# A change to a kernel

A Trainium2 kernel in raw Bass. Each change is traced through the code before it is run; then its result is given, and at the end why.

## The inputs

From the reference program:

~~~python
D_MODEL = 1024
BATCH = 1
SEQ = 256
DEPTH = 1
D_MIX = D_MODEL
D_LRU = D_MIX // 2
D_ATTN = D_MIX - D_LRU
N_LRU_BLOCKS = 8
LRU_BLOCK = D_LRU // N_LRU_BLOCKS
CONV_WIDTH = 4
LRU_C = 8.0
N_HEADS = 8
HEAD_DIM = D_ATTN // N_HEADS
MOBA_BLOCK = 256
MOBA_TOPK = 3
Q_CHUNK = 32
REL_BUCKETS = 32
REL_MAX_DIST = 128
N_GROUPS = 4
EXPERTS_PER_GROUP = 8
N_EXPERTS = N_GROUPS * EXPERTS_PER_GROUP
EXPERT_TOPK = 2
D_EXPERT = 256
MOE_ROWS = 128
LN_EPS = 1e-5
DEEPNORM_ALPHA = (2.0 * DEPTH) ** 0.25
DEEPNORM_BETA = (8.0 * DEPTH) ** -0.25
N_MOD = 6
D_IN_PROJ = 2 * D_LRU + 3 * D_ATTN
DEPTH_2 = 4
N_MIXERS = 3
N_SUB = 3
NORM_EPS = 1e-6
D_FF = 2816
MACARON_W = 0.5
N_A = (DEPTH_2 + 2) // 3
N_B = (DEPTH_2 + 1) // 3
N_C = DEPTH_2 // 3
N_A_VRES = max(N_A - 1, 0)
RW_HEAD = 64
RW_HEADS = D_MODEL // RW_HEAD
RW_DECAY_LORA = max(32, int(round(1.8 * D_MODEL ** 0.5 / 32)) * 32)
RW_AAA_LORA = max(32, int(round(1.8 * D_MODEL ** 0.5 / 32)) * 32)
RW_GN_EPS = 64e-5
MB_GROUPS = 8
def setup_inputs(seed=0):
    out = dict(first_inputs(seed))
    for name, value in second_inputs(seed + 1).items():
        if name != "x":
            out[name + "_2"] = value
    return out
def setup_inputs(seed=0):
    import zlib
    import numpy as np
    out = dict(_drawn_inputs(seed))
    spreads = {}
    factors = {'b_ada': 3.141,
     'conv_b': 7.651,
     'w_gate_a': 2.778,
     'b_gate_a': 8.0,
     'b_gate_x': 8.0,
     'norm_lru_g': 8.0,
     'norm_attn_g': 8.0,
     'b_router_group': 8.0,
     'b_router_expert': 26.595,
     'rw_w1_2': 8.0,
     'rw_w2_2': 8.0,
     'rw_a0_2': 6.151,
     'rw_k_k_2': 3.685,
     'rw_k_a_2': 3.339,
     'rw_ln_w_2': 5.434,
     'rw_ln_b_2': 8.0,
     'rw_v0_2': 64.0,
     'rw_v1_2': 21.52,
     'mb_conv_b_2': 7.457,
     'mb_D_2': 3.614,
     'mb_norm_g_2': 4.056,
     'sw_q_norm_2': 8.0,
     'sw_k_norm_2': 8.0,
     'sw_sinks_2': 64.0,
     'rw_v2_2': 8.0}
    for name, (base, spread) in spreads.items():
        noise = np.random.default_rng([zlib.crc32(name.encode()), seed]).standard_normal(out[name].shape)
        drawn = base * np.exp(spread * noise) if base else spread * noise
        out[name] = jnp.asarray(drawn.astype(out[name].dtype))
    for name, factor in factors.items():
        out[name] = (out[name] * factor).astype(out[name].dtype)
    return out
~~~

## The kernel

This version passes the check below. Parts that the changes do not touch are left out, as marked.

~~~python
from contextlib import ExitStack
import numpy as np
import concourse.bass as bass
from concourse import mybir
P = 128
SEQ = 256
D = 1024
KC = D // P
D_LRU, D_ATTN = 512, 512
HEADS_A, HEAD = 8, 64
REL_BUCKETS, REL_MAX_DIST = 32, 128
N_GROUPS, PER_GROUP = 4, 8
N_EXPERTS = N_GROUPS * PER_GROUP
D_EXPERT = 256
WINDOWS = N_GROUPS + 1
DEPTH_2, N_SUB = 4, 3
D_FF = 2816
GLU = 256
LN_EPS, NORM_EPS, GN_EPS = 1e-5, 1e-6, 64e-5
ALPHA = 2.0 ** 0.25
# ... lines 21 to 26 stand in the diff
LEVELS = 6
HALF = P // 2
F32 = mybir.dt.float32
ALU = mybir.AluOpType
ACT = mybir.ActivationFunctionType
AX = mybir.AxisListType.X
# ... lines 33 to 40 left out
def rows_padded(w):
    out = np.zeros((P, w.shape[1]), w.dtype)
    out[:w.shape[0]] = w
    return out
def glu_unit(wa, wb, wo):
    down = wo.reshape(2, P, D).transpose(1, 0, 2).reshape(P, 2 * D)
    return np.concatenate(columns_of_blocks(wa) + columns_of_blocks(wb) + [down], axis=1)
def expert_unit(w1, w3, w2):
# ... lines 49 to 54 stand in the diff
        for j in range(0, cols, P):
            plan.append(((name, j // P), k // P * min(P, cols - j)))
    blocks("w_in", D, 2 * D_LRU + 2 * D_ATTN)
    plan += [(("w_v", j), 2 * D) for j in range(2)]
    plan += [(("gate_a", 0), D_LRU), (("gate_x", 0), D_LRU)]
    blocks("w_out", D, D)
# ... lines 61 to 64 left out
    for i in range(DEPTH_2):
        for j in range(D_FF // GLU):
            plan.append(((f"ffn{i}0", j), UNIT))
        if i % 3 == 0:
# ... lines 69 to 76 left out
            blocks(f"a1{n}", D, 64)
            plan.append(((f"w2{n}", 0), D))
            plan.append(((f"a2{n}", 0), D))
            blocks(f"g1{n}", D, 160)
            plan.append(((f"g2{n}", 0), D))
            plan.append(((f"g2{n}", 1), D))
# ... lines 83 to 89 stand in the diff
            plan.append((("sw_v", 0), 2 * D))
            blocks("sw_o", D, D)
        plan.append(("unit", 0))
        for j in range(D_FF // GLU):
            plan.append(((f"ffn{i}1", j), UNIT))
    return plan
def place_weights(plan=None):
    place, fill, last = {}, [], {}
    full = True
    for key, n in plan or weight_plan():
# ... lines 100 to 111 left out
    rows, at = [], 0
    for u in range(len(fill)):
        rows.append(None if u in repeated else at)
        at += u not in repeated
    return rows, at
def weight_arrays(inp):
    out = {}
    def blocks(name, w):
        for j, a in enumerate(columns_of_blocks(w)):
            out[(name, j)] = a
# ... lines 122 to 126 left out
    for key in ("gate_a", "gate_x"):
# ... lines 128 to 143 left out
    for n in range(2):
# ... lines 145 to 147 left out
        for name, up, down in (("w", "rw_w1_2", "rw_w2_2"), ("a", "rw_a1_2", "rw_a2_2"), ("g", "rw_g1_2", "rw_g2_2")):
            blocks(f"{name}1{n}", inp[up][n])
            for j in range(0, inp[down].shape[1], P):
                w = inp[down][n, j:j + P]
                if name == "a":
                    w = np.concatenate([np.zeros_like(w), w])
# ... lines 154 to 160 stand in the diff
    k = qkv[:, q_end:k_end]
    crossed = k.reshape(D, 2, 2, HEAD)[:, :, ::-1].reshape(D, SW_KV * HEAD)
    blocks("sw_qk", np.concatenate([qkv[:, :q_end], k, crossed], axis=1))
    out[("sw_v", 0)] = columns_of_blocks(qkv[:, k_end:], 2 * P)[0]
    blocks("sw_o", inp["sw_w_o_2"][0])
    return out
# ... lines 167 to 179 left out
    place, at = {}, 0
# ... lines 181 to 188 left out
        at, n = place[name]
# ... lines 190 to 214 left out
    at, n = place["router_b"]
# ... lines 216 to 222 left out
    place, at = {}, 0
# ... lines 224 to 227 left out
def const_array():
# ... lines 229 to 231 left out
        at, n = place[name]
# ... lines 233 to 237 left out
    row, col = i[:, None] % HALF, np.arange(HALF)[None, :]
# ... lines 239 to 268 left out
        self.sem = nc.semaphore(name).__enter__()
        self.before = 0
        self.made = 0
    def count(self, n):
        self.made += n
        return n
    def at(self, k):
        return self.before + k
class Core:
    def __init__(self, nc, stream, cols_dram, consts_dram, place, fill):
        self.nc, self.stream, self.place, self.fill = nc, stream, place, fill
        self.cols_dram, self.consts_dram = cols_dram, consts_dram
        self.rows, _ = stream_rows(place, fill)
# ... lines 282 to 284 left out
        at = nc.sbuf_base
# ... lines 286 to 288 left out
        at = nc.sbuf_base
        self.bufs = sb("bufs", [P, 10, 2048])
# ... lines 291 to 295 left out
        at = nc.sbuf_base
# ... lines 297 to 300 left out
        self.mod = sb("mod", [P, 9 * KC])
# ... lines 302 to 305 left out
        self.by_token = sb("by_token", [P, 8])
        self.zeros = nc.alloc_sbuf_tensor("zeros_split", [P, 4 * P], mybir.dt.float32r)
        self.rstd = sb("rstd", [P, SEQ])
        self.small = sb("small", [P, 704])
        self.state = sb("state", [P, 2, 512])
        self.narrow = self.state[:, 0, :].rearrange("p (b t) -> p b t", b=2)
        self.psum = nc.alloc_psum_tensor("banks", [P, 8, 512], F32)
# ... lines 313 to 323 left out
    def const(self, name):
        at, n = const_plan()[0][name]
        return self.consts[:, at:at + n]
    def load_const(self, sync, name, dst):
        at, n = const_plan()[0][name]
        s = self.event("constant_loaded")
        sync.dma_start(dst, self.consts_dram[:, at:at + n]).then_inc(s.sem, s.count(16))
        sync.wait_ge(s.sem, s.made)
    def col(self, name):
        at, n = column_plan()[0][name]
        return self.cols[:, at:at + n]
    def event(self, name):
        if name not in self.names:
            self.names[name] = Event(self.nc, name)
        return self.names[name]
# ... lines 339 to 342 left out
    def load_ahead(self, sync, upto_key, upto=0, after=None):
        if upto_key:
            upto = min(len(self.fill), self.place[upto_key][0] + SLOTS)
        for u in range(self.loaded_units, upto):
            if u >= SLOTS:
                sync.wait_ge(self.freed.sem, u - SLOTS + 1)
            n = self.fill[u]
            if self.rows[u] is None:
                expert = u - self.place[("moe", N_EXPERTS)][0]
                source = self.stream[bass.ds(self.group_base + expert, 1), :, 0:n].rearrange("a p n -> p (a n)")
            else:
                source = self.stream[self.rows[u], :, 0:n]
            sync.dma_start(self.ring[:, u % SLOTS, 0:n], source)\
                .then_inc(self.loaded[u % SLOTS].sem, self.loaded[u % SLOTS].count(16))
            if after:
                after(u - SLOTS)
        self.loaded_units = max(self.loaded_units, upto)
    def weights(self, pe, key):
        unit, at, n, _ = self.place[key]
        pe.wait_ge(self.loaded[unit % SLOTS].sem, 16 * (unit // SLOTS + 1))
        return self.ring[:, unit % SLOTS, at:at + n]
    def used(self, pe, key, instruction, done=None):
        last_of_unit = self.place[key][3]
        if done:
            instruction.then_inc(done.sem, done.count(1))
            if last_of_unit:
                pe.wait_ge(done.sem, done.made)
                pe.nop().then_inc(self.freed.sem, self.freed.count(1))
        elif last_of_unit:
            instruction.then_inc(self.freed.sem, self.freed.count(1))
    def project(self, pe, key, rhs, out, done=None, kcs=KC, m=P, arrived=None):
# ... lines 374 to 383 left out
    unit, at, n, _ = core.place[key]
# ... lines 385 to 388 left out
def weight_low(core, dve, b, key, slots):
    if b < core.split_early:
        return
    high, low = core.event("w_high"), core.event("w_low")
    unit, at, n, _ = core.place[key]
    dve.wait_ge(high.sem, high.at(b + 1 - core.split_early))
    dve.tensor_tensor(core.ring_split[unit % SLOTS][:, at:at + n], core.ring[:, unit % SLOTS, at:at + n],
                      slots[b % len(slots)].bitcast(F32), ALU.subtract).then_inc(low.sem, low.count(1))
def weight_parts(core, b, key, slots, kcs=KC):
    unit, at, n, _ = core.place[key]
# ... lines 399 to 404 left out
def project_split(core, pe, b, key, slots, x, out, done, kcs=KC):
    low = core.event("w_low")
    w = weight_parts(core, b, key, slots, kcs)
    if b >= core.split_early:
        pe.wait_ge(low.sem, low.at(b + 1 - core.split_early))
    for k in range(kcs):
        last = three_products(pe, out, [part[:, k, :] for part in w], [part[:, k, :] for part in x], k == 0, k == kcs - 1)
    core.used(pe, key, last, done)
def project_first_pair(core, pe, keys, slots, x, bank, arrived, done, kcs=KC, per=1):
    low = core.event("w_low")
# ... lines 415 to 430 left out
def chain(core, eng, name):
    s = core.event(f"{name}_step")
    def link(instruction):
        instruction.then_inc(s.sem, s.count(1))
        eng.wait_ge(s.sem, s.made)
        return instruction
    return link
# ... lines 438 to 456 left out
        self.core, self.c_row = core, core.bufs[:, 3, D:2 * D]
        self.slots = [*b(7), core.bufs[:, 1, D:2 * D], core.bufs[:, 5, D:2 * D], core.state[:].rearrange("p a n -> p (a n)"),
                      *b(4), *b(5), *b(6), *b(7), *b(4), *b(5), *b(8), core.bufs[:, 3, 0:D], *b(9), *b(6)]
# ... lines 460 to 469 left out
        at = 4 * LATER_HALVES[i // 4] + i % 4
# ... lines 471 to 477 left out
        core, part = self.core, slice(at, at + KC)
        return dve.tensor_tensor(core.mod[:, part], core.mod_sums[:, part], core.col("b_ada")[:, part], ALU.add)
def first_ada_stage(core, x_in, cent, squares):
    slots = [core.bufs[:, 4 + 2 * q:6 + 2 * q, :].rearrange("p b n -> p (b n)") for q in range(3)] + [core.ring[:, 2, 0:4 * D]]
    c_row = core.bufs[:, 3, D:2 * D]
    table = core.small[:, 0:HEADS_A]
    rows = [core.bufs[:, 1 + q, :] for q in range(2)]
    buckets = core.bufs[:, 0, 0:2 * SEQ]
    bank = lambda h: core.psum[:, 4 + h % 4, :]
    with core.nc.Block() as block:
# ... lines 488 to 492 left out
        table_ready, buckets_loaded, distances, copied, stored = (
# ... lines 494 to 569 left out
def pair_sums(core, pool, squares, squared, paired, per=1, offset=0, pairs=KC // 2):
# ... lines 571 to 574 left out
def token_sums(core, pe, rows, bank, arrived, summed, n=KC, per=1, first=0):
# ... lines 576 to 582 left out
def paired_sums(core, pe, squares, bank, paired, squared, summed):
    ones = core.const("ones")[:, 0:1]
# ... lines 585 to 596 left out
        last = pe.matmul(core.psum[:, bank, 0:SEQ], core.const("ones"), rows[:, c, :], start=(c == 0), stop=(c == KC - 1))
    last.then_inc(summed.sem, summed.count(1))
def spread_tokens(core, pe, column, bank, spread, at=0):
    for t in range(2):
        last = pe.matmul(core.psum[:, bank, at + t * P:at + (t + 1) * P],
                         core.by_token[:, column + t:column + t + 1].to_broadcast([P, P]), core.const("ident"),
                         start=True, stop=True)
# ... lines 604 to 606 left out
        at = t * heads + 2 * c
        last = pe.matmul(core.psum[:, bank, at:at + 2], rows[:, c, t * P:(t + 1) * P], core.const("heads")[:, 0:P:HEAD], start=True, stop=True)
# ... lines 609 to 616 left out
def root_of_tokens(core, act, turn=0, n=2):
# ... lines 618 to 620 left out
def inverse_root_of_tokens(core, dve, bank, count, eps, turn=0, n=2):
# ... lines 622 to 627 left out
    def __init__(self, core, kind, squares, bank, eps=NORM_EPS, turn=0):
        self.core, self.kind, self.squares, self.bank, self.eps, self.turn = core, kind, squares, bank, eps, turn
# ... lines 630 to 635 left out
        core = self.core
# ... lines 637 to 671 left out
def center_stage(core, cent, squares, gain, shift, dst, mean_bank, pre=None, then=None, next_bank=6, before=None, beside=None):
# ... lines 673 to 675 left out
        after = NextNorm(core, then, squares, next_bank, turn=1) if then else None
# ... lines 677 to 750 left out
def glu_stage(core, key, n, src, residual, ada=None, shift=None, early=0, pre=None, then=None, next_key=None, ahead=None):
    nc = core.nc
    unit0 = core.place[(key, 0)][0]
    work = core.bufs[:, 8, :]
# ... lines 755 to 759 left out
    after = NextNorm(core, then, core.buf(6), 0) if then else None
    next_early = 2 if next_key else 0
    with nc.Block() as block:
        y_done = core.event("glu_down_done")
        u_high, u_low, high, low, piece_used, act_done, h_ready, h_high, h_low = (core.event(s) for s in (
# ... lines 765 to 803 left out
        def _(pe):
# ... lines 805 to 824 left out
            def first_up_products():
                for b in range(2):
                    pe.wait_ge(low.sem, low.at(b + 1))
                for k in range(KC):
                    pe.wait_ge(u_low.sem, u_low.at(k + 1))
# ... lines 830 to 833 left out
                for b in range(2, 4):
                    pe.wait_ge(low.sem, low.at(b + 1))
# ... lines 836 to 838 left out
            def down_products(j, at, last_unit=False):
                pe.wait_ge(h_low.sem, h_low.at(at))
                for f in range(2):
                    slot = (f + 1) % 3 if last_unit else (f + 2) % 3
                    number = 6 * n - 2 + f if last_unit else down_piece(at, f)
                    pe.wait_ge(low.sem, low.at(number + 1))
# ... lines 845 to 865 left out
        def _(act):
# ... lines 867 to 915 left out
            for c in range(KC):
                if shift is not None:
                    apply_shift(core, act, u_split[:, :, 0, :], src, shift, c, u_high)
                else:
                    act.activation(u_split[:, c, 0, :], src[:, c, :], ACT.Copy).then_inc(u_high.sem, u_high.count(1))
# ... lines 921 to 960 left out
        def _(dve):
            def low_part(j, b, number, slot):
                dve.wait_ge(high.sem, high.at(number + 1))
                e = nc.vector.tensor_tensor(w_split[:, slot, 1, :], piece(j, b), w_split[:, slot, 0, :].bitcast(F32), ALU.subtract)
                e.then_inc(low.sem, 1)
# ... lines 966 to 978 left out
            def freed(at):
                dve.wait_ge(low.sem, low.at(at))
# ... lines 981 to 1013 left out
            def u_low_part(c):
                dve.wait_ge(u_high.sem, u_high.at(c + 1))
# ... lines 1016 to 1020 left out
                e.then_inc(u_low.sem, u_low.count(1))
# ... lines 1022 to 1043 left out
            def next_low(b):
                next_unit = core.place[(next_key, 0)][0]
                dve.wait_ge(high.sem, high.at(6 * n + b + 1))
                nc.vector.tensor_tensor(w_split[:, b, 1, :], core.ring[:, next_unit % SLOTS, b * D:(b + 1) * D],
                                        w_split[:, b, 0, :].bitcast(F32), ALU.subtract).then_inc(low.sem, 1)
            def ahead_low(b):
# ... lines 1050 to 1052 left out
                nc.vector.tensor_tensor(core.ring_split[unit % SLOTS][:, at:at + size], core.ring[:, unit % SLOTS, at:at + size],
                                        slot.bitcast(F32), ALU.subtract).then_inc(low.sem, 1)
# ... lines 1055 to 1079 left out
            a_summed.made += n
            b_summed.made += n
            a_copied.made += n
            b_copied.made += n
            h_low.made += n
            step.made += 8 * ranges
# ... lines 1086 to 1099 stand in the diff
    raw_rows = raw[:, 0:4 * (SEQ + 3)].rearrange("p (c t) -> p c t", c=4)
    u = (core.split_buf(0), core.split_buf(9))
    slots, v_slots = core.weight_slots(8), [core.bufs_split[:, 4, :], core.bufs_split[:, 5 + 1, :]]
    keys = [("w_in", j) for j in range(16)]
    with core.nc.Block() as block:
        projected, raw_copied, u_high, u_low, convolved, summed = (
# ... lines 1106 to 1108 left out
        def pair(g):
            return core.psum[:, g, :].rearrange("p (c t) -> p c t", t=SEQ)
        def v_piece(p, low=False):
# ... lines 1112 to 1118 left out
        def _(sync):
            core.load_ahead(sync, None, SLOTS - 1)
            sync.wait_ge(u_low.sem, u_low.at(KC))
# ... lines 1122 to 1138 left out
        def _(act):
# ... lines 1140 to 1155 left out
            for p in range(2):
                unit = core.place[("w_v", p)][0]
                act.wait_ge(core.loaded[unit % SLOTS].sem, 16 * (unit // SLOTS + 1))
                if p == 0:
                    act.wait_ge(convolved.sem, convolved.at(2))
# ... lines 1161 to 1163 left out
        def _(dve):
            link = chain(core, dve, "dve")
            w = core.col("conv_w")
            def convolve(g):
                dve.wait_ge(projected.sem, projected.at(2 * g + 2))
                dve.tensor_copy(raw_rows[:, 2 * g:2 * g + 2, 3:], pair(g)).then_inc(raw_copied.sem, raw_copied.count(1))
# ... lines 1170 to 1179 left out
                last.then_inc(convolved.sem, convolved.count(1))
# ... lines 1181 to 1200 left out
def lru_stage(core, xc, y_act, out, r, i, a, th, u, bias, later):
    lam, s = core.col("lam"), core.small
    neg, pos, e, t, z, sp, c8, nc8 = (s[:, 4 * k:4 * k + 4] for k in range(8))
    with core.nc.Block() as block:
# ... lines 1205 to 1207 left out
        read = core.event("rows_read")
        @block.sync
        def _(sync):
            for t in range(2):
                for h in range(HEADS_A):
                    src = bass.AP(core.scratch.tensor, h * 2 * SEQ + (SEQ - 1) - t * P, [[HEADS_A * 2 * SEQ - 1, P], [1, SEQ]])
                    sync.dma_start(bias[:, h, t, :], src).then_inc(read.sem, read.count(16))
# ... lines 1215 to 1223 left out
        def _(act):
            act.wait_ge(small_in.sem, small_in.at(1))
            act.activation(e, neg, ACT.Exp).then_inc(small_exp.sem, small_exp.count(1))
# ... lines 1227 to 1233 left out
            for c in range(4):
                act.activation(a[:, c, :], r[:, c, :], ACT.Exp, scale=c8[:, c:c + 1])
                act.activation(th[:, c, :], r[:, c, :], ACT.Tanh, scale=nc8[:, c:c + 1]).then_inc(decays.sem, decays.count(1))
# ... lines 1237 to 1261 left out
def attention_stage(core, heads, q, k, v, bias, out, s_buf, p_buf, pt_buf, sinks=None, beside=None):
    scale = HEAD ** -0.5
# ... lines 1264 to 1266 left out
    with core.nc.Block() as block:
        scored, maxed, exped, normed, turned, turned_sb, attended, stored = (
# ... lines 1269 to 1274 left out
        def _(pe):
# ... lines 1276 to 1281 left out
            def turn(h):
                pe.wait_ge(normed.sem, normed.at(h + 1))
                if h >= 2:
                    pe.wait_ge(turned_sb.sem, turned_sb.at(h - 1))
# ... lines 1286 to 1288 left out
                last.then_inc(turned.sem, turned.count(1))
            def attend(h):
                pe.wait_ge(turned_sb.sem, turned_sb.at(h + 1))
# ... lines 1292 to 1308 left out
        def _(dve):
# ... lines 1310 to 1319 left out
            def softmax_out(h):
                dve.wait_ge(exped.sem, exped.at(h + 1))
# ... lines 1322 to 1333 left out
        def _(act):
            def exps(h):
                act.wait_ge(maxed.sem, maxed.at(h + 1))
                if h >= 2:
                    act.wait_ge(turned.sem, turned.at(h - 1))
# ... lines 1339 to 1343 left out
                e.then_inc(exped.sem, exped.count(1))
            def turned_copy(h):
                act.wait_ge(turned.sem, turned.at(h + 1))
                if h >= 2:
                    act.wait_ge(attended.sem, attended.at(h - 1))
                act.activation(pt_buf(h), bank(1, h), ACT.Copy).then_inc(turned_sb.sem, turned_sb.count(1))
# ... lines 1350 to 1363 left out
def first_output_stage(core, merged, residual, pre, later):
    y = core.psum[:, 0:4, :].rearrange("p b (c t) -> p (b c) t", t=SEQ)
    after = NextNorm(core, "mean", None, 6)
    high, low, w_slots = core.split_buf(1), core.split_buf(0), core.weight_slots(2)
    keys = [("w_out", j) for j in range(KC)]
    with core.nc.Block() as block:
        projected = core.event("projected")
        u_high, u_low = core.event("u_high"), core.event("u_low")
# ... lines 1372 to 1414 left out
def output_stage(core, key, n, rows, high, low, slots, residual, pre, next_key=None):
    y = core.psum[:, 0:4, :].rearrange("p b (c t) -> p (b c) t", t=SEQ)
    after = NextNorm(core, "root", core.buf(9), 4)
# ... lines 1418 to 1420 left out
    keys = [(key, j) for j in range(KC)]
    with core.nc.Block() as block:
        projected, w_high, w_low, u_high, u_low = (core.event(s) for s in ("projected", "w_high", "w_low", "u_high", "u_low"))
# ... lines 1424 to 1471 left out
def moe_stage(core, u, residual, gate):
# ... lines 1473 to 1479 left out
    at = 2 * n
# ... lines 1481 to 1509 left out
    turned = lambda j: core.psum[:, 2 + (j + 1) % 2, 0:SEQ]
# ... lines 1511 to 1513 left out
    after = NextNorm(core, "mean", None, 0)
# ... lines 1515 to 1531 left out
    with nc.Block() as block:
# ... lines 1533 to 1537 left out
        u_high, u_low, high, low, piece_used, act_done, h_ready, h_turned, h_high, h_low = (core.event(x) for x in (
# ... lines 1539 to 1552 left out
        def _(pe):
            ident, ones = core.const("ident"), core.const("ones")
# ... lines 1555 to 1560 left out
            def weight(number, j, b, columns):
# ... lines 1562 to 1897 left out
def first_block(core, x_in):
# ... lines 1899 to 1908 left out
    bias = core.buf(8, 2).rearrange("p (h a) t -> p h a t", h=HEADS_A)
    lru_stage(core, xc, y_act, lru_out, core.spare[:].rearrange("p (c t) -> p c t", t=SEQ), core.buf(6)[:, 0:4, :], core.buf(6)[:, 4:8, :],
              core.buf(4)[:, 0:4, :], core.buf(4)[:, 4:8, :], bias, later)
    rows = lambda x, h: x[HEAD * (h % 2):HEAD * (h % 2) + HEAD, h // 2, :]
# ... lines 1913 to 1936 left out
    center_stage(core, core.buf(1), core.buf(2), core.gain, sh2, u, 7, before=shift_sums)
# ... lines 1938 to 1941 left out
    slots, v_high_part = core.weight_slots(8), core.bufs_split[:, 3, :]
    keys = [("sw_qk", j) for j in range(12)]
    with core.nc.Block() as block:
        projected, u_high, u_low, v_high, v_low = (core.event(s) for s in ("projected", "u_high", "u_low", "v_high", "v_low"))
# ... lines 1946 to 1953 left out
        def v_piece(low=False):
# ... lines 1955 to 2044 left out
    rows = lambda x, c, h: x[HEAD * (h % 2):HEAD * (h % 2) + HEAD, c, :]
# ... lines 2046 to 2055 left out
def rwkv_wide_stage(core, n, h, dx, xs, outs, narrow_inputs, shift):
# ... lines 2057 to 2061 left out
    slots = core.weight_slots(8)
    keys = [(f"{name}{n}", j) for name in "rvk" for j in range(KC)]
    B = len(keys)
    narrow = core.narrow[0:32, 0, :]
    with core.nc.Block() as block:
        projected, evacuated, shifted, dx_ready, mixed, x_high, x_low, narrow_sums, narrow_ready, gated = (core.event(s) for s in (
            "projected", "evacuated", "norm_shifted", "dx_ready", "mixed", "x_high", "x_low", "narrow_sums", "narrow_ready", "gate_sums"))
        gate_ready, first_read, v_stored = core.event("gate_ready"), core.event("v_first_read"), core.event("v_first_stored")
        def pair(g):
            return core.psum[:, g % 6, :].rearrange("p (c t) -> p c t", t=SEQ)
# ... lines 2072 to 2217 left out
        at = RW_HEADS - 2 - 2 * c
        last = pe.matmul(out, slide[:, at:at + RW_HEADS], x[:, c, :], start=(c == 0), stop=(c == KC - 1))
# ... lines 2220 to 2223 left out
        last = pe.matmul(out[base:base + HEAD, c * SEQ:(c + 1) * SEQ],
                         core.const("ident")[0:RW_HEADS, h:h + 1].to_broadcast([RW_HEADS, HEAD]), by_head, start=True, stop=True)
    return last
def rwkv_scale_stage(core, n, h, dx, x_w, x_g, x_a, r, k, v, lw, a, g):
# ... lines 2228 to 2236 left out
    rate = -float(np.exp(-0.5))
# ... lines 2238 to 2273 left out
                    last = dve.tensor_tensor_scan(by_chunk(lw)[:, p, :], core.const("ones"), by_chunk(lw)[:, p, :], 0.0, ALU.mult, ALU.add)
# ... lines 2275 to 2419 left out
def rwkv_chunk_stage(core, r, k, v, a, b, squares, wides, tails, rest, centering):
# ... lines 2421 to 2432 left out
    state = core.state[:, 0, :].rearrange("p (c m) -> p c m", m=HEAD)
# ... lines 2434 to 2437 left out
    zeros = core.zeros
# ... lines 2439 to 2445 left out
    blocks = (lower, upper)
# ... lines 2447 to 2453 left out
    with core.nc.Block() as block:
# ... lines 2455 to 2465 left out
            def rows(x, n, g, h, half=slice(0, P)):
                return x[HEAD * (h % 2):HEAD * (h % 2) + HEAD, 4 * g + h // 2, n * P + half.start:n * P + half.stop]
# ... lines 2468 to 2655 left out
        def _(act):
            def copy(out, src, waited, count, signal):
# ... lines 2658 to 2818 left out
def rwkv_norm_stage(core, n, y, cent, squares, bonus, g, out, loads):
    values = core.small[:, 256:256 + 2 * RW_HEADS]
    pair = lambda x, q: x[:, 2 * q:2 * q + 2, :]
    with core.nc.Block() as block:
# ... lines 2823 to 2849 left out
        def _(dve):
# ... lines 2851 to 2854 left out
            def bonus_and_gate(q):
                dve.wait_ge(normed.sem, normed.at(2 * q + 2))
                dve.wait_ge(bonus_ready.sem, bonus_ready.at(q + 1))
                dve.tensor_tensor(pair(cent, q), pair(cent, q), pair(bonus, q), ALU.add).then_inc(added.sem, added.count(1))
# ... lines 2859 to 2869 left out
def rwkv(core, i):
# ... lines 2871 to 2874 left out
    rwkv_scale_stage(core, n, h, dx, x_w, x_g, x_a, r, k, v, lw, a, g)
    last_unit = core.place[(f"g2{n}", 1)][0]
    idle = [core.ring[:, u % SLOTS, :] for u in (last_unit, last_unit + 3)]
    tail = core.ring[:, (last_unit + 2) % SLOTS, core.fill[last_unit + 2]:]
    rwkv_chunk_stage(core, r, k, v, core.buf(0), a, core.buf(2), idle, [tail[:, q * 2048:(q + 1) * 2048] for q in range(2)],
                     [core.bufs[:, 1, 0:1024], core.bufs[:, 1, 1024:2048], core.spare[:]], core.small[:, 512:512 + P])
# ... lines 2881 to 2900 stand in the diff
                if g >= 7:
                    pe.wait_ge(evacuated.sem, evacuated.at(g - 6))
# ... lines 2903 to 2916 stand in the diff
                act.wait_ge(convolved.sem, convolved.at(q + 1))
                act.activation(xbc[:, 2 * q:2 * q + 2, :], xbc[:, 2 * q:2 * q + 2, :], ACT.Silu)
            def first_taps(q):
                act.wait_ge(evacuated.sem, evacuated.at(z_pairs + q + 1))
                for c in (2 * q, 2 * q + 1):
                    e = act.activation(xbc[:, c, :], raws[q % 3][:, c % 2, 0:SEQ], ACT.Identity,
# ... lines 2923 to 2929 stand in the diff
                if c in (0, 2, 4):
# ... lines 2931 to 2941 stand in the diff
                    act.wait_ge(padded.sem, padded.at(1))
# ... lines 2943 to 2949 stand in the diff
            silu(pairs - z_pairs - 1)
        @block.vector
        def _(dve):
            link = chain(core, dve, "dve")
            for q in range(3):
                last = dve.memset(raws[q][:, :, 0:3], 0.0)
            last.then_inc(padded.sem, padded.count(1))
# ... lines 2957 to 2963 left out
            w = core.col("mb_conv_w")
            def taps(q, k):
                for c in (2 * q, 2 * q + 1):
                    last = dve.scalar_tensor_tensor(xbc[:, c, :], raws[q % 3][:, c % 2, k:k + SEQ], w[:, 32 * k + c:32 * k + c + 1],
                                                    xbc[:, c, :], ALU.mult, ALU.add)
                if k < 3:
# ... lines 2970 to 2979 stand in the diff
                        taps(q, 1)
# ... lines 2981 to 3039 stand in the diff
def mamba_scan_stage(core, x, z, b, c_, x_tok, b_tok, acum, by_token, part, decay, row_part, state):
    H = MB_HEADS
    dt, ac = (by_token[:, q * 2 * H:(q + 1) * 2 * H].rearrange("p (a h) -> p a h", a=2) for q in range(2))
    weight = by_token[:, 4 * H:5 * H]
    m = part[:, 0:1024].rearrange("p (h a t) -> p h a t", h=4, a=2)
    d = decay.rearrange("p (h a t) -> p h a t", h=4, a=2)
# ... lines 3046 to 3050 left out
    with core.nc.Block() as block:
# ... lines 3052 to 3057 left out
        rows = [core.psum[:, at:at + 2, :].rearrange("p b (h a t) -> p (b h) a t", h=2, a=2) for at in (1, 6)]
        @block.tensor
        def _(pe):
# ... lines 3061 to 3111 left out
            square_sums(MB_GROUPS - 1).then_inc(summed.sem, summed.count(1))
# ... lines 3113 to 3120 left out
        def _(act):
# ... lines 3122 to 3124 left out
            def row_exps(g):
# ... lines 3126 to 3128 left out
                act.activation(cs[g % 2], rows[g % 2][:, :, 1, :], ACT.Exp).then_inc(sig["rows_exp"].sem, sig["rows_exp"].count(1))
            def decays(g):
                act.wait_ge(sig["diffs"].sem, sig["diffs"].at(g + 1))
                act.activation(d, d, ACT.Exp).then_inc(sig["decays"].sem, sig["decays"].count(1))
# ... lines 3133 to 3150 left out
        def _(dve):
# ... lines 3152 to 3212 left out
            for c in range(2 * MB_GROUPS):
                if c % 4 == 0:
                    dve.wait_ge(spread.sem, spread.at(c // 2 + 2))
                dve.scalar_tensor_tensor(x[:, c, :], x[:, c, :], core.col("mb_norm_g")[:, c:c + 1], spread_bank(c // 2), ALU.mult, ALU.mult)
    core.end_stage()
def mamba(core, i):
    u, z, x = core.buf(0), core.buf(1, 2), core.buf(3, 2)
    xbc = core.buf(3, 4)
# ... lines 3221 to 3230 stand in the diff
                 [core.bufs_split[:, q, :] for q in (5, 6, 7)], gated_residual(core), last_gain(core, i))
EARLY_RANGES = 4
def adaln_gain(core, dve, link, i, sub):
    scale = core.mod[:, (3 * sub + 1) * KC:(3 * sub + 2) * KC]
    g = core.col(f"norm_g{i}")[:, sub * KC:(sub + 1) * KC]
    if sub < 2:
# ... lines 3237 to 3241 left out
def layer_ffn(core, i, s, early, next_key=None, ahead=None):
    sub = 2 * s
    shift, gate = (core.mod[:, (3 * sub + v) * KC:(3 * sub + v + 1) * KC] for v in (0, 2))
    last = i + 1 == DEPTH_2 and s == 1
# ... lines 3246 to 3256 left out
    layer_ffn(core, i, 0, early=2 if i else 0, ahead=([(first, 0), (first, 1)], core.weight_slots(8)[0:2]))
    (rwkv, mamba, window_attention)[i % 3](core, i)
    layer_ffn(core, i, 1, early=0 if i % 3 == 1 else 3, next_key=f"ffn{i + 1}0" if i + 1 < DEPTH_2 else None)
def build(nc, place, fill, parts, stream, ada, c_rows, cols, consts, rel_bias, x_in, out):
    core = Core(nc, stream, cols, consts, place, fill)
    core.rel_bias, core.ada = rel_bias, ada
    core.c_rows = c_rows
    core.scratch = nc.dram_tensor("bias_rows", (P, HEADS_A, 2 * SEQ), F32, kind="Internal").ap()
# ... lines 3265 to 3271 left out
def kernel(**inputs):
# ... lines 3273 to 3278 left out
    weights = weight_arrays(inp)
# ... lines 3280 to 3298 left out
~~~

## The check

Each version is built for the chip and then run in the instruction-level simulator with its race detector on. The run must end, and the outputs must be finite and agree with the reference within bounds. A version can fail by a data race, a semaphore race, a deadlock, NaN or inf, wrong values, a read of memory that it has not written, or a refusal by the build. The simulator fills memory that was never written with NaN and refuses most reads of bytes that still belong to an earlier tile.

## Change 1, to the kernel above

~~~diff
--- before.py
+++ after.py
@@ -21,6 +21,7 @@
 RW_HEADS = D // HEAD
 MB_INNER, MB_GROUPS, MB_STATE, MB_HEADS = 2 * D, 8, 128, 32
 MB_CONV_DIM = MB_INNER + 2 * MB_GROUPS * MB_STATE
+MB_DT_AT = 4
 SW_Q, SW_KV = 16, 4
 NEG = -1e30
 SLOTS, UNIT = 4, 6144
@@ -49,6 +50,9 @@
     both = np.concatenate([w1, w3], axis=1)
     up = both.reshape(KC, P, 2 * D_EXPERT).transpose(1, 0, 2).reshape(P, KC * 2 * D_EXPERT)
     return np.concatenate([up, w2.reshape(2, P, D).transpose(1, 0, 2).reshape(P, 2 * D)], axis=1)
+def mamba_blocks():
+    rows = [("mb_in", j) for j in range((MB_INNER + MB_CONV_DIM) // P)]
+    return rows[:MB_DT_AT] + [("mb_dt", 0)] + rows[MB_DT_AT:]
 def weight_plan():
     plan = []
     def blocks(name, k, cols):
@@ -83,7 +87,8 @@
             plan.append(("unit", 0))
             blocks(f"o{n}", D, D)
         elif i % 3 == 1:
-            blocks("mb_in", D, 2 * MB_INNER + 2 * MB_GROUPS * MB_STATE + MB_HEADS)
+            for key in mamba_blocks():
+                plan.append((key, D))
             blocks("mb_out", MB_INNER, D)
         else:
             blocks("sw_qk", D, (SW_Q + 2 * SW_KV) * HEAD)
@@ -154,7 +159,9 @@
                 out[(f"{name}2{n}", j // P)] = rows_padded(w)
     blocks("v11", inp["rw_v1_2"][0])
     out[("v21", 0)] = rows_padded(inp["rw_v2_2"][0])
-    blocks("mb_in", inp["mb_w_in_2"][0])
+    blocks("mb_in", inp["mb_w_in_2"][0][:, :-MB_HEADS])
+    dt = inp["mb_w_in_2"][0][:, -MB_HEADS:]
+    blocks("mb_dt", np.concatenate([dt, np.zeros((D, P - MB_HEADS), np.float32)], axis=1))
     blocks("mb_out", inp["mb_w_out_2"][0])
     qkv = inp["sw_w_qkv_2"][0]
     q_end, k_end = SW_Q * HEAD, (SW_Q + SW_KV) * HEAD
@@ -1086,14 +1093,16 @@
             core.freed.made += n
     core.end_stage()
     core.split_early = len(ahead[0]) if ahead else 0
-def log1p_series(dve, link, out, e, t, z):
+def log1p_series(dve, link, out, e, t, z, beside=None):
     link(dve.tensor_scalar(t, e, 2.0, None, ALU.add))
     link(dve.reciprocal(t, t))
     link(dve.tensor_tensor(z, e, t, ALU.mult))
     link(dve.tensor_tensor(t, z, z, ALU.mult))
     link(dve.tensor_scalar(out, t, 1.0 / 17, None, ALU.mult))
-    for n in (15, 13, 11, 9, 7, 5, 3):
+    for k, n in enumerate((15, 13, 11, 9, 7, 5, 3)):
         link(dve.scalar_tensor_tensor(out, out, 1.0 / n, t, ALU.add, ALU.mult))
+        if beside:
+            beside(k)
     link(dve.scalar_tensor_tensor(out, out, 1.0, z, ALU.add, ALU.mult))
     link(dve.tensor_scalar(out, out, 2.0, None, ALU.mult))
 def first_projection_stage(core, rows, shift, raw, xc, y_act, qk, v_tok, later):
@@ -2881,20 +2890,25 @@
     rwkv_norm_stage(core, n, r, core.buf(1), core.buf(2), core.buf(3), g, core.buf(0), last_unit + SLOTS)
     output_stage(core, f"o{n}", KC, core.buf(0), core.split_buf(6), core.split_buf(0), core.weight_slots(7), gated_residual(core),
                  last_gain(core, i), f"ffn{i}1")
-def mamba_projection_stage(core, rows, shift, z, xbc, raw, dt_raw):
+def mamba_projection_stage(core, rows, shift, z, xbc, raw, work, dt, acum):
     z_pairs, pairs = MB_INNER // P // 2, (MB_INNER + MB_CONV_DIM) // P // 2
     u = (core.split_buf(7), core.split_buf(0))
     slots = core.weight_slots(8)
-    keys = [("mb_in", j) for j in range(2 * pairs)]
+    keys = mamba_blocks()
+    H = MB_HEADS
+    e, t, s, pos = (work[0:H, q * SEQ:(q + 1) * SEQ] for q in range(4))
+    a_neg = core.small[0:H, 0:1]
     raws = [raw[:, q * 2 * (SEQ + 3):(q + 1) * 2 * (SEQ + 3)].rearrange("p (c t) -> p c t", c=2) for q in range(3)]
     with core.nc.Block() as block:
-        projected, evacuated, padded, convolved, u_high, u_low, first_tap = (
-            core.event(s) for s in ("projected", "evacuated", "padded", "convolved", "u_high", "u_low", "first_tap"))
+        projected, evacuated, padded, convolved, u_high, u_low, first_tap, exp_in, exped = (
+            core.event(q) for q in ("projected", "evacuated", "padded", "convolved", "u_high", "u_low", "first_tap", "exp_in", "exped"))
         def pair(g):
             return core.psum[:, g % 7, :].rearrange("p (c t) -> p c t", t=SEQ)
+        def block_of(j):
+            return j + (j >= MB_DT_AT)
         @block.sync
         def _(sync):
-            core.load_ahead(sync, ("mb_in", 2 * pairs))
+            core.load_ahead(sync, keys[-1])
         @block.tensor
         def _(pe):
             for g in range(pairs):
@@ -2903,14 +2917,11 @@
                 if g == 0:
                     project_first_pair(core, pe, keys[0:2], slots, u, core.psum[:, 0, :], u_low, projected)
                     continue
+                if 2 * g == MB_DT_AT:
+                    project_split(core, pe, MB_DT_AT, keys[MB_DT_AT], slots, u, core.psum[:, 7, 0:SEQ], projected)
                 for c in range(2):
-                    project_split(core, pe, 2 * g + c, keys[2 * g + c], slots, u, pair(g)[:, c, :], projected)
-            w = core.weights(pe, ("mb_in", 2 * pairs)).rearrange("p (k m) -> p k m", k=KC)
-            for part in range(2):
-                for k in range(KC):
-                    last = pe.matmul(core.psum[0:MB_HEADS, 7, 0:SEQ], w[:, k, :], u[part][:, k, :].bitcast(F32),
-                                     start=(part == k == 0), stop=(part == 1 and k == KC - 1))
-            core.used(pe, ("mb_in", 2 * pairs), last, projected)
+                    b = block_of(2 * g + c)
+                    project_split(core, pe, b, keys[b], slots, u, pair(g)[:, c, :], projected)
         @block.scalar
         def _(act):
             def silu(q):
@@ -2923,7 +2934,7 @@
                                        bias=core.col("mb_conv_b")[:, c:c + 1], scale=core.col("mb_conv_w")[:, c:c + 1])
                 e.then_inc(first_tap.sem, first_tap.count(1))
             def weights(b):
-                if b < 2 * pairs:
+                if b < len(keys):
                     weight_high(core, act, b, keys[b], slots, projected)
             for c in range(KC):
                 apply_shift(core, act, u[0], rows, shift, c, u_high)
@@ -2931,11 +2942,17 @@
                     weights(c // 2)
             weights(3)
             for g in range(pairs):
-                weights(2 * g + 4)
-                act.wait_ge(projected.sem, projected.at(2 * g + 2))
+                last = block_of(2 * g + 1)
+                if 2 * g == MB_DT_AT:
+                    weights(MB_DT_AT + 4)
+                    act.wait_ge(exp_in.sem, exp_in.at(1))
+                    act.activation(a_neg, core.col("mb_A_log")[0:H, :], ACT.Exp)
+                    act.activation(e, e, ACT.Exp).then_inc(exped.sem, exped.count(1))
+                weights(last + 3)
+                act.wait_ge(projected.sem, projected.at(last + 1))
                 if g < z_pairs:
                     act.activation(z[:, 2 * g:2 * g + 2, :], pair(g), ACT.Silu).then_inc(evacuated.sem, evacuated.count(1))
-                    weights(2 * g + 5)
+                    weights(last + 4)
                     continue
                 q = g - z_pairs
                 if q == 0:
@@ -2943,7 +2960,7 @@
                 if q >= 3:
                     act.wait_ge(convolved.sem, convolved.at(q - 2))
                 act.activation(raws[q % 3][:, :, 3:], pair(g), ACT.Copy).then_inc(evacuated.sem, evacuated.count(1))
-                weights(2 * g + 5)
+                weights(last + 4)
                 first_taps(q)
                 if q >= 1:
                     silu(q - 1)
@@ -2970,10 +2987,28 @@
                     link(last)
                 else:
                     last.then_inc(convolved.sem, convolved.count(1))
-            for b in range(3, 2 * pairs + 4):
-                if b < 2 * pairs:
+            def low(b):
+                if b < len(keys):
                     weight_low(core, dve, b, keys[b], slots)
-                q, second = (b - 2 * z_pairs - 4) // 2, b % 2
+            for b in range(3, MB_DT_AT + 4):
+                low(b)
+            dve.wait_ge(projected.sem, projected.at(MB_DT_AT + 1))
+            link(dve.tensor_scalar(dt, core.psum[0:H, 7, 0:SEQ], core.col("mb_dt_bias")[0:H, :], None, ALU.add))
+            link(dve.tensor_scalar(pos, dt, 0.0, None, ALU.max))
+            dve.scalar_tensor_tensor(e, dt, -1.0, dt, ALU.mult, ALU.min).then_inc(exp_in.sem, exp_in.count(1))
+            low(MB_DT_AT + 4)
+            dve.wait_ge(exped.sem, exped.at(1))
+            log1p_series(dve, link, dt, e, t, s, lambda n: low(MB_DT_AT + 5 + n // 4) if n % 4 == 3 else None)
+            low(MB_DT_AT + 8)
+            link(dve.tensor_tensor(dt, dt, pos, ALU.add))
+            link(dve.tensor_scalar(t, dt, a_neg, -1.0, ALU.mult, ALU.mult))
+            for ck in range(2):
+                last = dve.tensor_tensor_scan(acum[:, ck * P:(ck + 1) * P], core.const("ones")[0:H, :], t[:, ck * P:(ck + 1) * P],
+                                              0.0, ALU.mult, ALU.add)
+            link(last)
+            for b in range(MB_DT_AT + 9, len(keys) + 4):
+                low(b)
+                q, second = divmod(b - 2 * z_pairs - 5, 2)
                 if q >= 0:
                     if not second:
                         dve.wait_ge(first_tap.sem, first_tap.at(q + 1))
@@ -2981,59 +3016,46 @@
                     else:
                         taps(q, 2)
                         taps(q, 3)
-            dve.wait_ge(projected.sem, projected.at(2 * pairs + 1))
-            dve.tensor_copy(dt_raw, core.psum[0:MB_HEADS, 7, 0:SEQ])
     core.end_stage()
-def mamba_prepare_stage(core, x, b, x_tok, b_tok, work, dt_raw, acum, by_token):
+def mamba_prepare_stage(core, x, b, x_tok, b_tok, work, dt, acum, by_token):
     H = MB_HEADS
-    rows = lambda q: work[0:H, q * SEQ:(q + 1) * SEQ]
-    e, t, s, dt, decay, pos = (rows(q) for q in range(6))
-    a_neg = core.small[0:H, 0:1]
+    decay, weight = (work[0:H, q * P:(q + 1) * P] for q in range(2))
     ident = core.const("ident")
     with core.nc.Block() as block:
-        exp_in, exped, rate, acum_ready, decay_ready, dt_tokens, turned, turned_sb, dt_weight = (core.event(q) for q in (
-            "exp_in", "exped", "rate", "acum_ready", "decay_ready", "dt_tokens", "turned", "turned_sb", "dt_weight"))
+        decay_ready, dt_tokens, turned, turned_sb, turned_too, dt_weight = (core.event(q) for q in (
+            "decay_ready", "dt_tokens", "turned", "turned_sb", "turned_too", "dt_weight"))
         groups = [(x, x_tok, ck, q) for ck in range(2) for q in range(4)] + [(b, b_tok, 0, q) for q in range(2)]
         @block.tensor
         def _(pe):
             for n, (src, dst, ck, q) in enumerate(groups):
                 if n >= 7:
-                    pe.wait_ge(turned_sb.sem, turned_sb.at(n - 6))
+                    copied = (turned_sb, turned_too)[(n - 7) % 2]
+                    pe.wait_ge(copied.sem, copied.at((n - 7) // 2 + 1))
                 for c in range(4):
                     last = pe.transpose(core.psum[:, n % 7, c * P:(c + 1) * P], src[:, 4 * q + c, ck * P:(ck + 1) * P], ident)
                 last.then_inc(turned.sem, turned.count(1))
             pe.wait_ge(dt_weight.sem, dt_weight.at(1))
-            for n, (src, ck) in enumerate(((dt, 0), (dt, 1), (acum, 0), (acum, 1), (pos, 0))):
+            for n, (src, ck) in enumerate(((dt, 0), (dt, 1), (acum, 0), (acum, 1), (weight, 0))):
                 last = pe.transpose(core.psum[:, 7, n * H:(n + 1) * H], src[:, ck * P:(ck + 1) * P], ident[0:H, 0:H])
             last.then_inc(dt_tokens.sem, dt_tokens.count(1))
         @block.scalar
         def _(act):
-            act.wait_ge(exp_in.sem, exp_in.at(1))
-            act.activation(a_neg, core.col("mb_A_log")[0:H, :], ACT.Exp)
-            act.activation(e, e, ACT.Exp).then_inc(exped.sem, exped.count(1))
-            act.wait_ge(acum_ready.sem, acum_ready.at(1))
-            act.activation(decay[:, 0:P], acum[:, 0:P], ACT.Exp, bias=acum[:, P - 1:P], scale=-1.0)\
-                .then_inc(decay_ready.sem, decay_ready.count(1))
+            act.activation(decay, acum[:, 0:P], ACT.Exp, bias=acum[:, P - 1:P], scale=-1.0).then_inc(decay_ready.sem, decay_ready.count(1))
             for n, (src, dst, ck, q) in enumerate(groups):
-                act.wait_ge(turned.sem, turned.at(n + 1))
-                act.activation(dst[:, ck, 4 * q * P:4 * (q + 1) * P], core.psum[:, n % 7, :], ACT.Copy)\
-                    .then_inc(turned_sb.sem, turned_sb.count(1))
+                if n % 2 == 0:
+                    act.wait_ge(turned.sem, turned.at(n + 1))
+                    act.activation(dst[:, ck, 4 * q * P:4 * (q + 1) * P], core.psum[:, n % 7, :], ACT.Copy)\
+                        .then_inc(turned_sb.sem, turned_sb.count(1))
         @block.vector
         def _(dve):
-            link = chain(core, dve, "dve")
-            link(dve.tensor_scalar(dt_raw, dt_raw, core.col("mb_dt_bias")[0:H, :], None, ALU.add))
-            link(dve.tensor_scalar(pos, dt_raw, 0.0, None, ALU.max))
-            dve.scalar_tensor_tensor(e, dt_raw, -1.0, dt_raw, ALU.mult, ALU.min).then_inc(exp_in.sem, exp_in.count(1))
-            dve.wait_ge(exped.sem, exped.at(1))
-            log1p_series(dve, link, dt, e, t, s)
-            link(dve.tensor_tensor(dt, dt, pos, ALU.add))
-            link(dve.tensor_scalar(t, dt, a_neg, -1.0, ALU.mult, ALU.mult))
-            for ck in range(2):
-                last = dve.tensor_tensor_scan(acum[:, ck * P:(ck + 1) * P], core.const("ones")[0:H, :], t[:, ck * P:(ck + 1) * P],
-                                              0.0, ALU.mult, ALU.add)
-            last.then_inc(acum_ready.sem, acum_ready.count(1))
-            dve.wait_ge(decay_ready.sem, decay_ready.at(1))
-            dve.tensor_tensor(pos[:, 0:P], dt[:, 0:P], decay[:, 0:P], ALU.mult).then_inc(dt_weight.sem, dt_weight.count(1))
+            for n, (src, dst, ck, q) in enumerate(groups):
+                if n % 2:
+                    dve.wait_ge(turned.sem, turned.at(n + 1))
+                    dve.tensor_copy(dst[:, ck, 4 * q * P:4 * (q + 1) * P], core.psum[:, n % 7, :])\
+                        .then_inc(turned_too.sem, turned_too.count(1))
+                if n == 3:
+                    dve.wait_ge(decay_ready.sem, decay_ready.at(1))
+                    dve.tensor_tensor(weight, dt[:, 0:P], decay, ALU.mult).then_inc(dt_weight.sem, dt_weight.count(1))
             dve.wait_ge(dt_tokens.sem, dt_tokens.at(1))
             dve.tensor_copy(by_token, core.psum[:, 7, 0:5 * H])
     core.end_stage()
@@ -3221,10 +3243,10 @@
     b, c_ = core.buf(5), core.buf(6)
     x_tok = core.bufs[:, 7:9, :]
     b_tok = core.bufs[:, 0:1, 0:1024]
-    dt_raw, acum = core.state[0:MB_HEADS, 0, 0:SEQ], core.state[0:MB_HEADS, 0, SEQ:2 * SEQ]
+    dt, acum = core.state[0:MB_HEADS, 0, 0:SEQ], core.state[0:MB_HEADS, 0, SEQ:2 * SEQ]
     by_token, state = core.state[:, 1, 0:5 * MB_HEADS], core.state[:, 1, 5 * MB_HEADS:5 * MB_HEADS + 4 * HEAD]
-    mamba_projection_stage(core, u, core.mod[:, 3 * KC:4 * KC], z, xbc, core.bufs[:, 9, :], dt_raw)
-    mamba_prepare_stage(core, x, b, x_tok, b_tok, core.bufs[:, 9, :], dt_raw, acum, by_token)
+    mamba_projection_stage(core, u, core.mod[:, 3 * KC:4 * KC], z, xbc, core.bufs[:, 9, :], core.bufs[:, 6, :], dt, acum)
+    mamba_prepare_stage(core, x, b, x_tok, b_tok, core.bufs[:, 9, :], dt, acum, by_token)
     mamba_scan_stage(core, x, z, b, c_, x_tok, b_tok, acum, by_token, core.bufs[:, 9, :], core.bufs[:, 0, 1024:2048],
                      core.spare[:, 0:512], state)
     output_stage(core, "mb_out", MB_INNER // P, x, core.split_buf(0, 2), core.split_buf(3, 2),
~~~

### Trace

1. Hunks in order.
- `MB_DT_AT = 4`; `mamba_blocks()` puts `("mb_dt", 0)` after four `mb_in` blocks. `weight_plan` and `weight_arrays` follow it, with dt padded to 128 columns.
- `log1p_series` gains `beside(k)`.
- `mamba_projection_stage`, tensor queue: dt block into bank 7. Scalar queue: `block_of`, new `exp_in`/`exped`. Vector queue: dt chain between `low(...)` calls, results in `dt`, `acum` (`core.state`), scratch in `bufs[0:32, 6, 0:1024]`.
- `mamba_prepare_stage`: evacuation split between `turned_sb` and `turned_too`, `decay`/`weight` in `work`.
- `mamba`: new arguments.

2. Plan sizes. MB_INNER + MB_CONV_DIM = 2048 + 4096 = 6144, so 48 `mb_in` blocks plus dt make 49, each 1024 wide. The array drops the last 32 columns, leaving 6144, and dt is 32 + 96 zeros = 128 columns, so key and width agree. Assuming units fill to 6144 (packing lines are left out), 48 blocks fill eight units and the 49th opens a ninth. `keys[-1]` is `("mb_in", 47)` at position 48, the same unit the old last key had. Closed.

3. Tensor queue. g = 0 does blocks 0, 1; g = 1 blocks 2, 3; g = 2 first does block 4 into `core.psum[:, 7, 0:SEQ]`, then `block_of(4)` = 5 and `block_of(5)` = 6; g = 23 does 47 and 48. Pairs use banks g % 7 = 0..6, so bank 7 is free for the vector read after `projected.at(5)`. Block b gives `projected` value b + 1.

4. Scalar queue. g = 0: `last` = 1, weights 4, 5. g = 1: `last` = 3, weights 6, 7. g = 2: weights 8, then `exp_in`, the exps, `last` = 6, weights 9, wait `projected.at(7)`, weights 10. g = 3: `last` = 8, weights 11, wait 9, weights 12. Every number up to 48 is prepared exactly once, stopped by `b < len(keys)`.

5. Does the exp handshake cycle? The vector queue does low 3..7, waits `projected.at(5)`, gives `exp_in`, then `low(8)` waits for high 8, which the scalar queue issued before waiting on `exp_in`. Blocks 4 to 7 need only lows up to 7. No cycle there, for three or four slots.

6. Scratch. `xbc` is bufs 3..6 with 32 chunks of 256; e, t, s, pos occupy chunks 24..27 of partitions 0..31. The scalar queue writes chunk 24 in `first_taps(12)`, at g = 20, after `convolved.at(10)`, and those increments follow the dt chain on the vector queue. That write is ordered. Whether `weight_slots(8)` touches buf 6 or `core.state` stands in left-out lines.

7. Are all low parts made? The vector sequence must be 3, 4, ..., 48. It reads: `for b in range(3, MB_DT_AT + 4)` gives 3..7; `low(MB_DT_AT + 4)` gives 8; the lambda; `low(MB_DT_AT + 8)` gives 12; the loop `range(MB_DT_AT + 9, ...)` starts at 13. So the lambda has to supply 9, 10 and 11. The series enumerates (15, 13, 11, 9, 7, 5, 3), so k runs 0..6. `if n % 4 == 3` holds at k = 3 only, and there `n // 4` = 0, giving `low(9)`. k = 7 never comes. Blocks 10 and 11 are skipped.

8. What the skip does to the counts. `weight_low` increments `w_low` once per call, and `project_split` waits `low.at(b + 1 - core.split_early)`. The part before 3 is left out, but lows 0..2 are the old code's and the diff leaves them alone. After `low(9)` the semaphore stands at 10 - split_early. Block 9 passes. `low(12)` needs high 12, which the scalar queue issues at g = 3 after `projected.at(9)`; block 8 needs low 9 increments counted from zero, available. So `low(12)` runs and lifts the count to 11 - split_early, which lets block 10 pass.

9. Block 10 then reads its low part from `core.ring_split`, where the subtraction never ran (assuming `weight_parts` reads the place `weight_low` writes). It would find the full weight there and add it again, and block 11 likewise: finite wrong z channels. No unordered access results: `low(12)` waited for a later high count than block 10 needs, so the load and high part of 10 are covered.

10. Does it stop in the middle? From here block b passes on the increment of `low(b + 2)`. That call needs high b + 2. For `last` = 10 (g = 4), blocks 9 and 10 need lows 9 and 12; high 12 came at g = 3. For `last` = 18 (g = 8), block 18 needs `low(20)`, high 20 having been issued after `projected.at(17)` at g = 7. The vector queue at b = 21 waits `first_tap.at(1)`, given at g = 8 after block 18; low 20 precedes it. So the pipeline keeps moving.

11. The end. Block 46 passes on `low(48)`, the last real call; `low(b)` for 49..52 does nothing since `b < len(keys)` fails. The count finishes at 47 - split_early. Block 47 waits for 48 - split_early. No further instruction increments `w_low` in this stage. The tensor queue stops before block 47; the scalar queue at g = 23 waits `projected.at(49)`; the vector queue waits for `first_tap.at(16)`, which follows that. Nothing can move.

12. Prepare stage, briefly. n = 7 waits `turned_sb.at(1)` (group 0, bank 0), n = 8 `turned_too.at(1)` (group 1), n = 9 `turned_sb.at(2)` (group 2, bank 2); bank reuse matches. `decay_ready` comes from the first scalar instruction. This part is sound but is not reached.

13. Weighing. The wrong low parts of blocks 10 and 11 would show only in the outputs, and the outputs are never produced, because the shortfall of two increments on `w_low` is certain on every schedule. The forecast is a hang in the mamba projection stage, with the tensor queue waiting on `w_low` for block 47.

Verdict before the run: it deadlocks (chance of passing: 3 in 100).

### Result

The version read memory that it had not written, or went out of bounds.

~~~text
RuntimeError: Attempt to read data for sbuf tensor ring_split3_52 (id: 12) accessed memory that's potentially conflicting with
  - ring (line 290, 
~~~

## Trying a fix

Steps 7 and 9 found this: blocks 10 and 11 get no low part. `ring_split3_52` is likely the view `project_split` reads for block 10; bytes there still belong to `ring` ("line 290", then cut). The refusal precedes step 11's hang. The lambda must supply `low` 9, 10 and 11.

~~~diff
--- before.py
+++ after.py
@@ -2999,5 +2999,5 @@
             low(MB_DT_AT + 4)
             dve.wait_ge(exped.sem, exped.at(1))
-            log1p_series(dve, link, dt, e, t, s, lambda n: low(MB_DT_AT + 5 + n // 4) if n % 4 == 3 else None)
+            log1p_series(dve, link, dt, e, t, s, lambda n: low(MB_DT_AT + 5 + n // 2) if n % 2 else None)
             low(MB_DT_AT + 8)
             link(dve.tensor_tensor(dt, dt, pos, ALU.add))
~~~

Over k = 0..6 the odd values 1, 3 and 5 now give `low(9)`, `low(10)` and `low(11)`, before `low(12)`. Every block from 3 to 48 is prepared once, so `w_low` also covers block 47. Highs 9 to 12 need at most blocks 6 to 9 finished with three slots, and the earlier lows allow that, so no cycle. The remaining risk is a scratch overlap in left-out slot lines or a later stage not yet reached. Chance of passing: 84 in 100.

The patched version passed the check.

The run confirms that making lows 10 and 11 as well ends the refusal and that the stage ends (the patch also moves `low(9)` from k = 3 to k = 1); it does not show which block raised the message, and the patched version was not run on a chip. The patch cures the fault and takes back nothing of the change. Lows 10 and 11 could instead have been called just before `low(MB_DT_AT + 8)` (not run). "Three slots" in the forecast is a guess at left-out lines.

## Why change 1 failed

The deciding rule is the check's: it refuses most reads, under one tensor's name, of bytes that still belong to an earlier tensor, here `ring`. `w_low` is only a count, so a later piece's increment can pass the wait for an earlier piece that was never made. Before the change, one loop, `for b in range(3, 2 * pairs + 4)`, reached `weight_low` for every block from 3 to 47 in turn, so count and piece always agreed.

A chip would be harmed (not run). By the printed code, and by step 9's assumption that the left-out `weight_parts` reads the place that `weight_low` writes, a full weight would stand where its small remainder belongs, and two missing increments would later leave block 47 waiting for ever.

The trace in hindsight. Step 7 found the cause, and the counts in steps 8, 10 and 11 hold on recount. The failure was in step 9 and in the ranking of step 13. Step 9 said that block 10 "would find the full weight there and add it again" and called the result "finite wrong z channels". It treated the memory as plain bytes, though the check refuses most reads of bytes that still belong to another tensor.

The message reports that `ring_split3_52` conflicts with `ring`, and `weight_low` uses both names with the same unit and columns: it reads `core.ring[:, unit % SLOTS, at:at + n]` and writes `core.ring_split[unit % SLOTS][:, at:at + n]`. Step 9 itself relied on the two sharing bytes. With that, the read at block 10 is refused long before block 47 starves.

Step 13 then said that the skipped parts "would show only in the outputs" and ranked the hang first. The hang is a real second consequence by the count, but it is met later (not run). The patched version does not have it, since no low part is skipped.

To carry over. When calls that prepare numbered pieces are spread through a callback and a loop, list every number they produce. If one is missing while a counting semaphore still rises, look first at the reader of that piece and at which tensor name last owned its bytes, before following the shortfall to a hang.
